# A change to a kernel

A Trainium2 kernel in raw Bass. Each change is traced through the code before it is run; then its result is given, and at the end why.

## The inputs

From the reference program:

~~~python
D_MODEL = 1024
BATCH = 1
SEQ = 512
DEPTH = 1
POOL_WINDOWS = (2, 4, 8, 16)
N_POOL_GROUPS = len(POOL_WINDOWS)
POOL_GROUP_DIM = D_MODEL // 8
POOL_WIDTH = N_POOL_GROUPS * POOL_GROUP_DIM
SSD_WIDTH = D_MODEL
SSD_HEAD_DIM = 64
SSD_HEADS = SSD_WIDTH // SSD_HEAD_DIM
SSD_GROUPS = 2
HEADS_PER_GROUP = SSD_HEADS // SSD_GROUPS
SSD_STATE = 128
SSD_CONV = 4
SSD_CHUNK = 128
CONV_DIM = SSD_WIDTH + 2 * SSD_GROUPS * SSD_STATE
MIX_WIDTH = POOL_WIDTH + SSD_WIDTH
IN_PROJ_DIM = POOL_WIDTH + SSD_WIDTH + CONV_DIM + SSD_HEADS
PEER_HEADS = 8
PEER_TOPK = 16
N_KEYS = 128
N_EXPERTS = N_KEYS * N_KEYS
D_KEY = 256
PEER_BLOCK = 128
N_MOD = 6
EPS = 1e-6
N_META = 16
CHUNK = 64
N_PAD = CHUNK - N_META
GLA_HEADS = 4
GLA_DK = 128
GLA_DV = 256
GLA_KEY = GLA_HEADS * GLA_DK
GLA_VAL = GLA_HEADS * GLA_DV
GATE_RANK = 16
GATE_TAU = 16.0
SSM_WIDTH = D_MODEL
SSM_GROUP = 16
SSM_GROUPS = SSM_WIDTH // SSM_GROUP
SSM_STATE = 64
D_FF = 4 * D_MODEL
Q_END = GLA_KEY
def setup_inputs(seed=0):
    out = dict(first_inputs(seed))
    for name, value in second_inputs(seed + 1).items():
        if name != "x":
            out[name + "_2"] = value
    return out
def setup_inputs(seed=0):
    import zlib
    import numpy as np
    out = dict(_drawn_inputs(seed))
    spreads = {}
    factors = {'norm_mix': 4.142,
     'norm_ffn': 4.466,
     'pool_b': 7.705,
     'conv_b': 4.951,
     'ssd_norm': 5.695,
     'a_re_2': 8.0,
     'b_re_2': 3.555,
     'b_im_2': 3.54,
     'c_re_2': 3.595,
     'c_im_2': 3.537,
     'b_glu_2': 4.681}
    for name, (base, spread) in spreads.items():
        noise = np.random.default_rng([zlib.crc32(name.encode()), seed]).standard_normal(out[name].shape)
        drawn = base * np.exp(spread * noise) if base else spread * noise
        out[name] = __import__('jax').numpy.asarray(drawn.astype(out[name].dtype))
    for name, factor in factors.items():
        out[name] = (out[name] * factor).astype(out[name].dtype)
    return out
~~~

## The kernel

This version passes the check below. Parts that the changes do not touch are left out, as marked.

~~~python
import numpy as np
from contextlib import ExitStack, contextmanager
import concourse.bass as bass
from concourse import mybir
F32 = mybir.dt.float32
F32R = mybir.dt.float32r
U32 = mybir.dt.uint32
ALU = mybir.AluOpType
ACT = mybir.ActivationFunctionType
AX = mybir.AxisListType
P = 128
D, T = 1024, 512
KT = D // P
EPS = 1e-6
POOL_G = 4
HEADS, HD = 16, 64
CH = 128
NCH = T // CH
PH, TOPK, NKEY = 8, 16, 128
SLOTS = PH * TOPK
META = 16
T2 = T + META
GLH, DV = 4, 256
GC = 64
GCH = [(0, META)] + [(META + GC * c, GC) for c in range(T // GC)]
S5G, S5H, S5N = 64, 16, 64
SB = 8
NB = T2 // SB
GP = P // S5H
ER = 4
EROUNDS = NKEY // ER
SPLIT_ORDER = [("d", 0), ("d", 1), ("u", 0), ("u", 1), ("d", 2), ("u", 2), ("d", 3), ("u", 3)]
CONST = {}
# ... lines 34 to 39 left out
NCONST = _at
PAR = {}
# ... lines 42 to 47 left out
NPAR = _at
TWO_PI = 2.0 * np.pi
MAGIC = 12582912.0
C1 = 6.28125
C2 = float(np.float32(TWO_PI - 6.28125))
PI_IN = 3.1415925
STAGES = {
# ... lines 55 to 58 left out
SPLIT = ("in2", "r2", "ogla", "glu", "out2", "ff1a", "ff2a", "ff1b", "ff2b")
NSLOT, SLOT = 4, 2048
SHARED = {
# ... lines 62 to 93 left out
PLACE = {}
# ... lines 95 to 97 left out
        assert _n not in PLACE
        PLACE[_n] = (_s, _at)
        _at += _w
class Sems:
    def __init__(self, nc, ctx):
        self.nc, self.ctx, self.made = nc, ctx, {}
    def __getitem__(self, name):
        name = PLACE.get(name, (name, 0))[0]
        if name not in self.made:
            self.made[name] = self.ctx.enter_context(self.nc.semaphore(name))
        return self.made[name]
    def base(self, name):
        return PLACE.get(name, (name, 0))[1]
FREE = "free"
class Turn:
    def __init__(self, eng, sems, own):
        self.eng, self.sems, self.own = eng, sems, own
        self.base, self.k, self.per, self.i = {}, {}, {}, None
    def do(self, ins, sem=None):
        if sem == FREE:
            return
        sem = sem or self.own
        later, sem = sem[0] == "~", sem.lstrip("~")
        ins.then_inc(self.sems[sem], 1)
        if self.i is None:
            self.base[sem] = self.base.get(sem, 0) + 1
            if later:
                return
            self.eng.wait_ge(self.sems[sem], self.sems.base(sem) + self.base[sem])
        else:
            self.k[sem] = self.k.get(sem, 0) + 1
            if later:
                return
            self.eng.wait_ge(self.sems[sem], self.i * self.per[sem] + (self.sems.base(sem) + self.base.get(sem, 0) + self.k[sem]))
    def wait(self, sem, value):
        self.eng.wait_ge(self.sems[sem], self.sems.base(sem) + value)
    @contextmanager
    def loop(self, n, **per):
        with self.eng.Fori(0, n) as i:
            self.i, self.per, self.k = i, per, {}
            yield i
            assert self.k == per, (self.k, per)
        self.i = None
        for sem, m in per.items():
            self.base[sem] = self.base.get(sem, 0) + m * n
def build(nc, io):
    ctx = ExitStack()
    with ctx:
        def sb(name, shape, dt=F32):
            return ctx.enter_context(nc.sbuf_tensor(name, shape, dt))
        S = Sems(nc, ctx)
        ARENA = 49408
        at = (nc.sbuf_base + 31) // 32 * 32
        A = nc.alloc_sbuf_tensor_at("arena", [P, ARENA], F32, offset=at)
        sb("fence", [P, ARENA + 8])
        PS = ctx.enter_context(nc.psum_tensor("psum", [P, 4096], F32))
        cst = sb("cst", [P, NCONST])
        par = sb("par", [P, NPAR])
        mod = sb("mod", [P, 48])
        gsc = sb("gsc", [P, 16])
        RS = sb("rs", [P, T2])
# ... lines 159 to 161 left out
        RING = 0
        X = NSLOT * SLOT
        XW = KT * T2
        H = X + XW
        R0 = H + XW
        def reg(off, n, parts=P):
            return A[0:parts, off:off + n]
        parts_r = {}
        def as_r(off, n, size, use="e"):
            for o in range(off, off + n, size):
                parts_r[use, o] = (size, nc.alloc_sbuf_tensor_at(f"{use}_r{o}", [P, size], F32R, offset=at + 4 * o))
        def rr(off, n, use="e"):
            o = max(o for w, o in parts_r if w == use and o <= off)
            assert off + n <= o + parts_r[use, o][0]
            return parts_r[use, o][1][:, off - o:off - o + n]
        def con(name, parts=P):
            a, w = CONST[name]
            return cst[0:parts, a:a + w]
        def pr(name, j=None):
            a, w = PAR[name]
            return par[:, a:a + w] if j is None else par[:, a + j:a + j + 1]
        def bank(b, w=512, parts=P):
            return PS[0:parts, b * 512:b * 512 + w]
        def pair(b, parts=P):
            return PS[0:parts, b * 1024:(b + 1) * 1024].rearrange("p (h x) -> p h x", h=2)[:, :, 0:T2 // 2]
        def halves(ap):
            return ap.rearrange("p (h x) -> p h x", h=2)
        def bc(ap, shape):
            return ap.broadcast_to(shape)
        ident = con("ident")
        ones = con("ones")
        causal = con("causal")
        XRAW = R0
        XRW = 4 + T
        CONV = XRAW + 12 * XRW
        Z = CONV + 12 * T
        YMIX = Z + 8 * T
        POOLU = YMIX + 12 * T
        PUW = 16 + T
        PTMP = POOLU + 4 * PUW
        SEL = PTMP + 2 * PUW
        XDTE = SEL + 2048
        CBM = XDTE + 3072
        assert CBM + 1024 <= ARENA
        XDT = XRAW
        MB_ = XRAW + 4096
        PWT = CBM + 1024
        assert PWT + 512 <= ARENA
        YTOK = POOLU
        HST = H
        BTOK = H + 3072
        ADA = POOLU
        CACT = YMIX
        DTB = YMIX + 4 * T
        QT = R0
        KEYS = QT + 16 * T
        SC = KEYS + 2048
        CAND = SC + 2048
        OH = CAND + 2048
        OH2 = OH + 2048
        PV = OH2 + 2048
        PUI = PV + 256
        PIF = PUI + 256
        TV = PIF + 256
        TU = TV + 128
        TF = TU + 3 * 128
        SELX = TF + 2 * 128
        GSTG = R0
        I1T, I2T, GT = X, X + T, X + 2 * T
        GB = 4
        OA, OB = RING + 4096, RING + 4096 + GB * 512
        YACC = R0
        GRING = YACC + 8 * T
        ACTB = GRING + ER * T
        WHI, WLO = ACTB + ER * T, ACTB + 2 * ER * T
        HHI = WLO + ER * T
        DHI, DLO = HHI + 8 * T, HHI + 8 * T + 2048
        UHI, ULO = DLO + 2048, DLO + 2048 + 4096
# ... lines 240 to 243 left out
        PROJ = R0
        PQ, PK, PVV, PU, PZG, PZS = (PROJ + T2 * n for n in (0, 4, 8, 16, 24, 32))
        TMP = PROJ + 40 * T2
        LA, DD, EE, QIN, KIN = (TMP + 4 * T2 * n for n in range(5))
        DEC = TMP + 20 * T2
        assert DEC + 36 <= ARENA
        KTOK, VTOK, ST, SM = DD, DD + 512, DD + 1536, LA
        RR = QIN
        UALL, YALL = PROJ, PROJ + 8 * T2
        Y8 = PROJ
        S5P = TMP
        WT, V9A, V9B, TT_, MSK = (S5P + 4096 + n for n in (0, 1152, 2304, 3456, 4480))
        WW, KALL = RING + 1024, RING + SLOT + 1024
        COS, SIN, SS, S2 = (S5P + 4096 + 5376 + 528 * n for n in range(4))
        RSX = COS
        assert S2 + 528 <= ARENA
        XN = H
        ANG, ANG2 = XN, XN + 528
        S5A = XN + 1056
        DT5, AR5, TH5, PH5, MG1, MG8, SN1, CS1, FR, FI = (S5A + 192 + 64 * n for n in range(10))
        BBP = S5A + 192 + 640
        LR, LI, LMG = BBP + 128, BBP + 128 + 576, RSX
        T5 = LI + 576
        assert T5 + 576 <= XN + XW
        FF, FFH = R0, R0 + 16 * T2
        ff = lambda m: (m % 4) * 4 * T2 + m // 4 * T2
        MO = R0 + 32 * T2
        XH1, XH2, XH3 = PZS, DD, R0 + 40 * T2
        for o_, size_, use_ in ((XN, T2, "l"), (XH3, T2, "l"), (XH1, T2, "p"), (XH2, XW, "p"), (PVV, T2, "p"),
                                (PU, T2, "p"), (PZG, T2, "p"), (FF, 4 * T2, "f")):
            as_r(o_, 32 * T2 if use_ == "f" else XW, size_, use_)
        for s_ in range(NSLOT):
            as_r(RING + s_ * SLOT + 1024, 1024, 1024, "l")
        MO2 = R0
        acol = small[:, 0:64]
        dtcol = small[:, 64:128]
        aend = small[:, 128:192]
        cdec = small[:, 192:256]
        eacs = small[:, 256:320]
        dtecol = small[:, 320:336]
        def wslot(s, kt, mcols=P):
            return reg(RING + s * SLOT, kt * mcols).rearrange("p (k m) -> p k m", k=kt)
# ... lines 286 to 299 left out
        def hi_lo(q):
            return RING + 2 * (q % 2) * SLOT + 1024, RING + (2 * (q % 2) + 1) * SLOT + 1024
        def load_split(sp, names):
            for name in names:
# ... lines 304 to 306 left out
                if first:
                    for s in range(NSLOT):
                        sp.dma_start(reg(RING + s * SLOT, 1024), src[s]).then_inc(S[f"w_in{s}"], 16)
                with sp.Fori(1 if first else 0, nt * parts // NSLOT) as i:
                    for s in range(NSLOT):
# ... lines 312 to 334 left out
        def rounds(i, m):
            return 0 if i is None else i * m
        def weights_hi(tn, name, i, v):
            parts = STAGES[name][2]
            s = v % NSLOT
            tn.wait(f"w_in{s}", rounds(i, 16 * parts) + 16 * (arr[name][s] + v // NSLOT + 1))
            tn.wait("unit_done", rounds(i, 4 * parts) + (units[name] + v - 1))
            tn.do(nc.scalar.activation(rr(hi_lo(v)[0], 1024, "l"), reg(RING + s * SLOT, 1024), ACT.Copy), "l_hi")
        def load_stage(sp, name):
# ... lines 344 to 347 left out
            if first:
                for s in range(NSLOT):
                    sp.dma_start(reg(RING + s * SLOT, n), src[s]).then_inc(S[f"w_in{s}"], 16)
            with sp.Fori(1 if first else 0, nt * parts // NSLOT) as i:
                for s in range(NSLOT):
# ... lines 353 to 372 left out
        def evacuate(tn, name, first, n, op, ahead=False):
            parts = STAGES[name][2]
            with tn.loop(n // 4, bank_free=4, **({"l_hi": 4} if ahead else {})) as i:
                for j in range(4):
                    tn.wait("unit_done", i * (4 * parts) + (units[name] + parts * (first + j + 1)))
                    op(j, i)
                    if ahead:
                        weights_hi(tn, name, i, first + j + 2)
        def ev(tn, name, first):
            tn.base["bank_free"] = 4 + tiles[name] + first
        def s5_count(i, u, m, c=0):
            return m * u + c if i is None else i * (2 * m) + (m * u + c)
        def s5_at(i, u, off, n):
            return A[:, off + n * u:off + n * (u + 1)] if i is None else A[:, bass.ds(i * (2 * n) + (off + n * u), n)]
        block = ctx.enter_context(nc.Block())
        @block.sync
        def _(sp):
            load_stage(sp, "in")
            load_stage(sp, "out")
            load_stage(sp, "query")
            def tile(src, i, r):
                return src[r] if i is None else src[bass.ds(i * ER + r, 1)].rearrange("o p n -> (o p) n")
            def load_down(i):
                for r in range(ER):
                    if i is not None:
                        sp.wait_ge(S["d_lo"], S.base("d_lo") + i * ER + (r - 3))
                    sp.dma_start(reg(RING + r * 1024, 1024), tile(io["down"], i, r)).then_inc(S[f"down_in{r}"], 16)
            def load_gates(i):
                for r in range(ER):
                    if i is not None:
                        sp.wait_ge(S["e_w"], S.base("e_w") + i * ER + (r - 3))
                    sp.dma_start(reg(GRING + r * T, T), tile(io["gates"], i, r)).then_inc(S[f"g_in{r}"], 16)
            def load_up(i):
                for r in range(ER):
                    if i is not None:
                        sp.wait_ge(S["u_lo"], S.base("u_lo") + i * ER + (r - 3))
                    sp.dma_start(reg(RING + 4096 + r * 1024, 1024), tile(io["up"], i, r)).then_inc(S[f"up_in{r}"], 16)
# ... lines 410 to 436 left out
        def _(pool):
            def alone(sem, value):
                pool.wait_ge(S["small_in"], 48)
                pool.wait_ge(S[sem], S.base(sem) + value)
# ... lines 441 to 470 left out
            def low(raw, hi, lo, ready, done, i, r):
                pool.wait_ge(S[ready], S.base(ready) + i * ER + (r + 1))
                nc.gpsimd.tensor_tensor(rr(lo, 1024), reg(raw, 1024), rr(hi, 1024).bitcast(F32), ALU.subtract)\
                    .then_inc(S[done], 1)
# ... lines 475 to 484 left out
            def lows(q, n):
                def one(i, q):
                    hi, lo = hi_lo(q)
                    pool.wait_ge(S["l_hi"], S.base("l_hi") + rounds(i, NSLOT) + (q + 1))
                    nc.gpsimd.tensor_tensor(rr(lo, 1024, "l"), reg(RING + q % NSLOT * SLOT, 1024),
                                            rr(hi, 1024, "l").bitcast(F32), ALU.subtract).then_inc(S["l_lo"], 1)
                if n >= NSLOT:
                    with pool.Fori(0, n // NSLOT) as i:
                        for s in range(NSLOT):
                            one(i, q + s)
                for s in range(n // NSLOT * NSLOT, n):
                    one(None, q + s)
# ... lines 497 to 513 left out
            for s in range(SB):
                pool.dma_start(yd[s], A[s * S5H:(s + 1) * S5H, YALL:YALL + S5G * NB]
                               .rearrange("p (g c) -> p g c", g=S5G)).then_inc(S["y_out"], 16)
            pool.wait_ge(S["y_out"], S.base("y_out") + 16 * SB)
            pool.dma_start(reg(Y8, 8 * T2).rearrange("p (t x) -> p t x", t=8),
                           io["y_d"].rearrange("t p x -> p t x")).then_inc(S["y8_in"], 16)
            lows(su["glu"], SPLITS - su["glu"])
            pool.wait_ge(S["fin"], S.base("fin") + 1)
            pool.dma_start(io["out"].rearrange("(k p) t -> p k t", p=P),
                           A[:, X:X + XW].rearrange("p (k t) -> p k t", k=KT)[:, :, META:T2]).then_inc(S["stored"], 16)
            pool.wait_ge(S["stored"], S.base("stored") + 16)
        @block.scalar
        def _(act):
# ... lines 527 to 529 left out
            def act_(out, in_, f, sem=None, **kw):
                do(sc.activation(out, in_, f, **kw), sem)
            def norm_root(out, src_bank, sem, scale=1.0 / D):
                act_(out, src_bank, ACT.Sqrt, sem, scale=scale, bias=EPS)
# ... lines 534 to 568 left out
            for h in range(HEADS):
                wait("seg", h + 1)
                m = reg(MB_ + (h % 2) * T, T)
                act_(m, m, ACT.Relu, scale=-1.0)
                act_(m, m, ACT.Exp, "dec_e", scale=-1.0)
            wait("yt_ready", 8)
            act_(reg(XRAW, 8 * T), reg(YMIX + 4 * T, 8 * T), ACT.Square, "sq2")
            wait("ss2", 1)
# ... lines 577 to 609 left out
                def gelu(r):
                    wait("e_u", i * ER + (r + 1))
                    wait("e_w", i * ER)
                    act_(reg(ACTB + r * T, T), bank(r), ACT.Gelu, "e_g")
# ... lines 614 to 656 left out
            def ev_u(j, i):
                dst = A[:, bass.ds(i * (4 * T2) + (PU + j * T2), T2)].rearrange("p (s c) -> p c s", s=SB)
                for h in range(2):
                    src = bank(2 * j + h, T2 // 2).rearrange("p (c s) -> p c s", s=SB)
                    act_(dst[:, h * NB // 2:(h + 1) * NB // 2, :], src, ACT.Copy, "bank_free" if h else None)
# ... lines 662 to 696 left out
            def s5_W():
                act_(reg(WW, 512), bank(0), ACT.Copy, "s5_W")
                act_(reg(WW + 512, 512), bank(1), ACT.Copy, "s5_W")
            def s5_part(i, u, more):
                wait("s5_Smm", s5_count(i, u, 1, 1))
                act_(halves(reg(SS, 528)), pair(3), ACT.Copy, "s5_S")
                wait("s5_Kmm", s5_count(i, u, 1, 1))
                wait("T_in", s5_count(i, u, 16 * SB))
                act_(reg(KALL, 512, 16), bank(2, 512, 16), ACT.Copy, "s5_K")
                act_(reg(KALL + 512, 512, 16), bank(3, 512, 16), ACT.Copy, "s5_K")
                wait("s5_ang", s5_count(i, u, 1, 1))
                act_(reg(SIN, 528), reg(ANG, 528), ACT.Sin, "s5_cs")
                act_(reg(COS, 528), reg(ANG2, 528), ACT.Sin, "s5_cs")
                if more:
                    wait("s5_Wmm", s5_count(i, u, 1, 2))
                    s5_W()
                wait("s5_ymm", s5_count(i, u, 1, 1))
                act_(halves(s5_at(i, u, YALL, 528)), pair(2), ACT.Copy, "s5_y")
# ... lines 715 to 745 left out
            def hidden(name, n=16):
                with tn.loop(n // 4, bank_free=4, l_hi=4) as i:
                    for j in range(4):
                        wait("unit_done", i * 4 + (units[name] + j + 1))
                        act_(halves(A[:, bass.ds(i * T2 + (FF + j * 4 * T2), T2)]), pair(j), ACT.Relu, "bank_free")
                        weights_hi(tn, name, i, j + 2)
# ... lines 752 to 773 left out
        def _(pe):
            mm = nc.tensor.matmul
            def w_(sem, v):
                pe.wait_ge(S[sem], S.base(sem) + v)
            def tok(off, w=T):
                return lambda k, c0, cw: A[:, off + k * w + c0:off + k * w + c0 + cw]
            def sumsq(src, n, w, out, sem, start=True):
                cols = [(0, w)] if w <= 512 else [(0, w // 2), (w // 2, w // 2)]
                for h, (c0, cw) in enumerate(cols):
                    for k in range(n):
                        last = mm(bank(out + h, cw), ones, reg(src + k * w + c0, cw), start=(k == 0), stop=(k == n - 1))
                last.then_inc(S[sem], 1)
            def drained(name):
                w_("bank_free", 4 + tiles[name] + STAGES[name][0])
            def T_(out, in_, n):
                return nc.tensor.transpose(out, in_, cst[0:n, 0:n])
            w_("small_in", 48)
            def ssd_diag(h):
                w_("mdec", h + 1)
                w_("xdt", 8)
                for c in range(NCH):
                    last = mm(bank(2 + c)[:, (h % 8) * HD:(h % 8 + 1) * HD], reg(MB_ + (h % 2) * T + c * CH, CH),
                              reg(XDT + c * 1024 + h * HD, HD), start=True, stop=True)
                last.then_inc(S["diag_mm"], 1)
# ... lines 798 to 877 left out
            def scores(tb):
                w_("sc_set", 4 * tb)
                for hh in range(16):
                    last = mm(bank(hh // 4)[:, (hh % 4) * P:(hh % 4 + 1) * P], reg(QT + hh * T + tb * P, P),
                              reg(KEYS + hh * P, P), start=True, stop=True)
                last.then_inc(S["sc_mm"], 1)
# ... lines 884 to 988 left out
            def s5_W():
                for g in range(GP):
                    last = T_(bank(g // 4)[:, (g % 4) * P:(g % 4 + 1) * P], reg(WT + g * P, P), P)
                last.then_inc(S["s5_Wmm"], 1)
            def s5_part(i, u, more):
                pe.wait_ge(S["s5_W"], S.base("s5_W") + s5_count(i, u, 2, 2))
                for g in range(GP):
                    uc = s5_at(i, u, UALL, GP * NB)[:, g * NB:(g + 1) * NB]
                    last = mm(bank(6 + g // 4)[:, (g % 4) * NB:(g % 4 + 1) * NB], reg(WW + g * P, P), uc,
                              start=True, stop=True)
                last.then_inc(S["s5_Smm"], 1)
                pe.wait_ge(S["s5_S"], S.base("s5_S") + s5_count(i, u, 1, 1))
                for h in range(2):
                    last = mm(bank(6 + h, 264), swap, reg(SS + h * 264, 264), start=True, stop=True)
                last.then_inc(S["s5_Zmm"], 1)
                v9 = (V9A, V9B)[u % 2]
                pe.wait_ge(S["s5_V9"], S.base("s5_V9") + s5_count(i, u, 1, 1))
                for g in range(GP):
                    last = mm(bank(2 + g // 4, 512, 16)[:, (g % 4) * P:(g % 4 + 1) * P], reg(BBP + g * 16, 16),
                              reg(v9 + g * 144, P), start=True, stop=True)
                last.then_inc(S["s5_Kmm"], 1)
                pe.wait_ge(S["s5_w"], S.base("s5_w") + s5_count(i, u, 1, 1))
                for h in range(2):
                    last = mm(bank(6 + h, 264), swap, reg(S2 + h * 264, 264), start=True, stop=True)
                last.then_inc(S["s5_Zmm"], 1)
                if more:
                    pe.wait_ge(S["s5_WT"], S.base("s5_WT") + s5_count(i, u, 1, 2))
                    s5_W()
                pe.wait_ge(S["s5_y"], S.base("s5_y") + s5_count(i, u, 1))
                pe.wait_ge(S["s5_H"], S.base("s5_H") + s5_count(i, u, 1, 1))
                pe.wait_ge(S["T_in"], S.base("T_in") + s5_count(i, u, 16 * SB, 16 * SB))
                for g in range(GP):
                    o = bank(4 + g // 4)[:, (g % 4) * NB:(g % 4 + 1) * NB]
                    uc = s5_at(i, u, UALL, GP * NB)[:, g * NB:(g + 1) * NB]
                    mm(o, reg(TT_ + g * P, P), uc, start=True, stop=False)
                    last = mm(o[:, 1:NB], reg(v9 + g * 144 + 16, P), reg(SS + g * NB, NB - 1), start=False, stop=True)
                last.then_inc(S["s5_ymm"], 1)
# ... lines 1026 to 1053 left out
        def _(dve):
# ... lines 1055 to 1057 left out
            def tt(out, a, b, op, sem=None):
                do(v.tensor_tensor(out, a, b, op), sem)
            def ts(out, a, s1, s2, op0, op1=None, sem=None):
                do(v.tensor_scalar(out, a, s1, s2, op0, op1) if op1 is not None else
                   v.tensor_scalar(out, a, s1, s2, op0), sem)
            def stt(out, a, s, b, op0, op1, sem=None):
                do(v.scalar_tensor_tensor(out, a, s, b, op0, op1), sem)
            def three(off, a, b=None):
                return reg(off, a * b).rearrange("p (a b) -> p a b", a=a)
            v.memset(tick[:, 0:1], 0.0).then_inc(S["bank_free"], 4)
            v.memset(tick[:, 1:2], 0.0).then_inc(S["g_mm"], GB)
            v.memset(tick[:, 2:3], 0.0).then_inc(S["g_evac"], GB)
            v.memset(tick[:, 3:4], 0.0).then_inc(S["e_acc"], 4)
            tn.base["e_acc"] = 4
            for m in range(12):
# ... lines 1073 to 1075 left out
            def mod_row(n):
                wait(f"ada_in{n % 8}", 16 * (n // 8 + 1))
                do(v.tensor_tensor_reduce(out=reg(CACT + 1024, D), in0=reg(ADA + (n % 8) * 1024, D), in1=reg(CACT, D),
                                          scale=1.0, scalar=0.0, op0=ALU.mult, op1=ALU.add,
                                          accum_out=mod[:, n:n + 1]), "mod_done")
            for n in range(16):
                mod_row(n)
            b_ada = pr("b_ada")
            tt(mod[:, 0:16], mod[:, 0:16], b_ada[:, 0:16], ALU.add)
            stt(gsc[:, 0:8], mod[:, 8:16], 1.0, pr("norm_mix"), ALU.add, ALU.mult)
            wait("rt1", 1)
            do(v.reciprocal(RS[:, 0:T], RS[:, 0:T]))
            wait("ss1", 1)
            def modulated(out, src, shift0, sem):
                for k in range(KT):
                    stt(reg(out + k * T, T), reg(src + k * T, T), gsc[:, k:k + 1], RS[:, 0:T], ALU.mult, ALU.mult)
                    ts(reg(out + k * T, T), reg(out + k * T, T), mod[:, shift0 + k:shift0 + k + 1], None, ALU.add,
                       sem=sem)
            modulated(H, X, 0, "h_ready")
            for n in range(16, 48):
                mod_row(n)
            tt(mod[:, 16:48], mod[:, 16:48], b_ada[:, 16:48], ALU.add)
            for m in range(4):
                do(v.memset(reg(POOLU + m * PUW, 16), 0.0))
            for m in range(2):
                do(v.memset(reg(PTMP + m * PUW, 16), 0.0))
            for m in range(12):
                wait("bank_free", 4 + tiles["in"] + m + 1)
                cw = PAR["conv_w"][0] + 4 * m
                src = XRAW + m * XRW + 1
                out = reg(CONV + m * T, T)
                ts(out, reg(src, T), par[:, cw:cw + 1], None, ALU.mult)
                for k in range(1, 4):
                    stt(out, reg(src + k, T), par[:, cw + k:cw + k + 1], out, ALU.mult, ALU.add,
# ... lines 1110 to 1139 left out
            stt(dt_, dtx, 0.0, dacs, ALU.max, ALU.add)
            ts(small[0:16, 324:325], small[0:16, 323:324], -1.0, None, ALU.mult)
            ts(dtx, dt_, small[0:16, 324:325], None, ALU.mult)
            do(v.tensor_tensor_scan(dacs, con("mask128", 16), dtx, 0.0, ALU.mult, ALU.add), "acs")
            ends = dacs.rearrange("p (c l) -> p c l", c=NCH)[:, :, CH - 1:CH].rearrange("p c o -> p (c o)")
            tt(small[0:16, 0:64].rearrange("p (h c) -> p h c", h=16),
               bc(cst[0:16, 0:16].unsqueeze(2), [16, 16, NCH]), bc(ends.unsqueeze(1), [16, 16, NCH]), ALU.mult, "aend_x")
            wait("acol_mm", 1)
            do(v.tensor_copy(small[:, 0:192], bank(6)[:, 0:192]), "acol_set")
            def cols(ap16, w):
                return bc(ap16.unsqueeze(2), [P, ap16.shape[1], w])
            for c in range(NCH):
                for b in range(2):
                    wait("xs_mm", 2 * c + b + 1)
                    tt(reg(XDT + c * 1024 + b * 512, 512).rearrange("p (h d) -> p h d", h=8),
                       bank(b).rearrange("p (h d) -> p h d", h=8),
                       cols(dtcol[:, c * 16 + b * 8:c * 16 + b * 8 + 8], HD), ALU.mult, "xdt")
            ae = aend.rearrange("p (h c) -> p h c", h=16)
            for c in range(3):
                tt(dtecol, ae[:, :, c:c + 1].rearrange("p h c -> p (h c)"), acol[:, c * 16:(c + 1) * 16], ALU.subtract,
                   "dte_x")
                wait("dte", c + 1)
                tt(reg(XDTE + c * 1024, 1024).rearrange("p (h d) -> p h d", h=16),
                   reg(XDT + c * 1024, 1024).rearrange("p (h d) -> p h d", h=16), cols(dtecol, HD), ALU.mult, "xdte")
            for g in range(2):
                wait("cb_mm", g + 1)
                tt(three(CBM + g * 512, 4, P), bank(2 + g).rearrange("p (c l) -> p c l", c=4),
                   bc(causal.unsqueeze(1), [P, 4, P]), ALU.mult, "cbm")
            wait("cdec", 1)
            cd = cdec.rearrange("p (h c) -> p h c", h=16)
            for c in range(3):
                for g in range(2):
                    wait("st_mm", 2 * c + g + 1)
                    hs = reg(HST + c * 1024 + g * 512, 512)
                    if c == 0:
                        do(v.tensor_copy(hs, bank(4 + g)), "hst")
                    else:
                        dk = cd[:, g * 8:(g + 1) * 8, c:c + 1].rearrange("p h c -> p (h c)")
                        tt(hs.rearrange("p (h d) -> p h d", h=8),
                           reg(HST + (c - 1) * 1024 + g * 512, 512).rearrange("p (h d) -> p h d", h=8),
                           cols(dk, HD), ALU.mult)
                        tt(hs, hs, bank(4 + g), ALU.add, "hst")
            ac3 = acol.rearrange("p (c h) -> p c h", c=4)
            wait("eacs", 1)
            for g in range(2):
                for h in range(8 * g, 8 * g + 9):
                    if h < 8 * g + 8:
                        wait("row_mm", h + 1)
                        if h >= 2:
                            wait("diag_mm", h - 1)
                        m = reg(MB_ + (h % 2) * T, T).rearrange("p (c l) -> p c l", c=4)
                        tt(m, bank(h % 2).rearrange("p (c l) -> p c l", c=4),
                           bc(ac3[:, :, h:h + 1], [P, 4, P]), ALU.subtract, "seg")
                    if h > 8 * g:
                        wait("dec_e", h)
                        m = reg(MB_ + ((h - 1) % 2) * T, T)
                        tt(m, m, reg(CBM + g * 512, 512), ALU.mult, "mdec")
                wait("diag_mm", 8 * (g + 1))
                for c in range(NCH):
                    y = reg(YTOK + c * 512, 512)
                    if c == 0:
                        if g:
                            wait("yt_mm", 4)
                        do(v.tensor_copy(y, bank(2)), "ytok")
                    else:
                        wait("yoff_mm", 3 * g + c)
                        tt(y.rearrange("p (h d) -> p h d", h=8), bank(6).rearrange("p (h d) -> p h d", h=8),
                           cols(eacs[:, c * 16 + 8 * g:c * 16 + 8 * g + 8], HD), ALU.mult, "yoff")
                        tt(y, y, bank(2 + c), ALU.add, "ytok")
                for m in range(4):
                    k = 4 * g + m
                    wait("yt_mm", k + 1)
                    y = reg(YMIX + (4 + k) * T, T)
                    stt(y, reg(CONV + k * T, T), pr("d_skip", k), bank(m % 2), ALU.mult, ALU.add)
                    tt(y, y, reg(Z + k * T, T), ALU.mult, "yt_ready")
            wait("rt2", 1)
            do(v.reciprocal(RS[:, 0:T], RS[:, 0:T]))
            for k in range(KT):
                y = reg(YMIX + (4 + k) * T, T)
                stt(y, y, pr("ssd_norm", k), RS[:, 0:T], ALU.mult, ALU.mult, "~ymix" if k < 7 else "ymix")
            for g in range(POOL_G):
                wait("pool_mm", g + 1)
                ts(reg(YMIX + g * T, T), bank(2 * (g % 2)), pr("pool_b", g), pr("pool_scale", g), ALU.add, ALU.mult,
                   "pool_out")
            ev(tn, "out", 0)
            evacuate(tn, "out", 0, 8, lambda j, i: stt(
                A[:, bass.ds(i * (4 * T) + (X + j * T), T)], bank(2 * j), mod[:, bass.ds(i * 4 + (16 + j), 1)],
                A[:, bass.ds(i * (4 * T) + (X + j * T), T)], ALU.mult, ALU.add, "bank_free"))
            do(v.memset(tick[:, 4:5], 0.0), "x1_ready")
            stt(gsc[:, 0:8], mod[:, 32:40], 1.0, pr("norm_ffn"), ALU.add, ALU.mult)
            wait("rt3", 1)
            do(v.reciprocal(RS[:, 0:T], RS[:, 0:T]))
            modulated(H, X, 24, "h2_ready")
            def top16(rows, vals, idx, sem):
                def each(f, sem=None):
                    for n, s in enumerate(rows):
                        v0, v1 = reg(vals + n * 16, 8), reg(vals + n * 16 + 8, 8)
                        u0, u1 = (reg(idx + n * 16 + m, 8).bitcast(U32) for m in (0, 8))
                        do(f(s, v0, v1, u0, u1), sem if n == len(rows) - 1 else FREE)
                each(lambda s, v0, v1, u0, u1: v.max(v0, s))
                each(lambda s, v0, v1, u0, u1: v.max_index(u0, v0, s))
                each(lambda s, v0, v1, u0, u1: v.match_replace(s, v0, s, -3.0e38))
                each(lambda s, v0, v1, u0, u1: v.max(v1, s))
                each(lambda s, v0, v1, u0, u1: v.max_index(u1, v1, s), sem)
# ... lines 1244 to 1288 left out
            for k in range(0, 8 * T, 2 * T):
                do(v.tensor_copy(rr(HHI + k, 2 * T), reg(H + k, 2 * T)))
                tt(rr(H + k, 2 * T), reg(H + k, 2 * T), rr(HHI + k, 2 * T).bitcast(F32), ALU.subtract,
                   "hsplit" if k == 6 * T else FREE)
            do(v.memset(reg(YACC, 8 * T), 0.0))
            with tn.loop(EROUNDS, dve_own=2 * ER, e_w=ER, e_acc=8) as i:
                for r in range(ER):
                    wait(f"g_in{r}", i * 16 + 16)
                    wait("e_g", i * ER + (r + 1))
                    if r == 0:
                        wait("e_y", i * 8)
                    a_ = reg(ACTB + r * T, T)
                    tt(a_, a_, reg(GRING + r * T, T), ALU.mult)
                    do(v.tensor_copy(rr(WHI + r * T, T), a_))
                    tt(rr(WLO + r * T, T), a_, rr(WHI + r * T, T).bitcast(F32), ALU.subtract, "e_w")
                for d in range(KT):
                    wait("e_y", i * 8 + (d + 1))
                    tt(reg(YACC + d * T, T), reg(YACC + d * T, T), bank(4 + d % 4), ALU.add, "e_acc")
            wait("unspilled", 16)
            for k in range(KT):
                y = reg(YACC + k * T, T)
                stt(y, y, mod[:, 40 + k:41 + k], reg(X + k * T, T), ALU.mult, ALU.add,
                    "~xf_ready" if k < 7 else "xf_ready")
            wait("rt4", 1)
            do(v.reciprocal(RS[:, 0:T], RS[:, 0:T]))
            for k in range(KT):
                stt(reg(X + k * T2 + META, T), reg(YACC + k * T, T), pr("norm_final", k), RS[:, 0:T], ALU.mult, ALU.mult,
                    "~h2in" if k < 7 else "h2in")
            def norm2(src, gname, sem, rt, out=XN):
                wait(rt, 1)
                do(v.reciprocal(RS[:, 0:T2], RS[:, 0:T2]))
                for k in range(KT):
                    stt(reg(out + k * T2, T2), reg(src + k * T2, T2), pr(gname, k), RS[:, 0:T2], ALU.mult, ALU.mult,
                        ("~" + sem if k < 7 else sem) if sem else (FREE if k < 7 else None))
            wait("meta_in", 16)
            norm2(X, "g_mix_pre", "xn_ready", "rt5")
            def in_parts(src, hi, sem, use="p", use_hi="l", before=None):
                for k in range(KT):
                    do(v.tensor_copy(rr(hi + k * T2, T2, use_hi), reg(src + k * T2, T2)), FREE if k < 7 else None)
                if before:
                    wait(before, 1)
                for k in range(KT):
                    tt(rr(src + k * T2, T2, use), reg(src + k * T2, T2), rr(hi + k * T2, T2, use_hi).bitcast(F32),
                       ALU.subtract, FREE if k < 7 else sem)
# ... lines 1333 to 1403 left out
            do(v.memset(reg(TT_, 1024), 0.0), "ogla_out")
            def reduced(x, t, n):
                ts(t, x, 1.0 / TWO_PI, MAGIC, ALU.mult, ALU.add)
                ts(t, t, MAGIC, None, ALU.subtract)
                stt(x, t, -C1, x, ALU.mult, ALU.add)
                stt(x, t, -C2, x, ALU.mult, ALU.add)
                ts(x, x, -PI_IN, PI_IN, ALU.max, ALU.min)
# ... lines 1411 to 1454 left out
            PB, QB, PC, QC = (S5P + 1024 * n for n in range(4))
# ... lines 1456 to 1461 left out
            tt(b3(V9A), b3(QB), f3(FI), ALU.mult)
            tt(b3(PB), b3(PB), f3(FR), ALU.mult)
            tt(b3(QB), b3(QB), f3(FR), ALU.mult)
            tt(reg(PB, 1024), reg(PB, 1024), reg(V9A, 1024), ALU.add)
            tt(reg(QB, 1024), reg(QB, 1024), reg(WT, 1024), ALU.subtract)
            def outer(out, l, b, n, sem=None):
                for g in range(GP):
                    tt(out[:, g], bc(l[:, g, 0:n].unsqueeze(2), [P, n, S5H]), bc(b[:, g, :].unsqueeze(1), [P, n, S5H]),
                       ALU.mult, sem if g == GP - 1 else FREE)
            def part(i, u, off, n):
                return s5_at(i, u, off, n).rearrange("p (g h) -> p g h", g=GP)
            def gsh(off, n):
                return reg(off, n * P).rearrange("p (g s h) -> p g s h", g=GP, s=n)
            def s5_WT(i, u):
                tmp = (V9A, V9B)[u % 2]
                outer(gsh(WT, SB), part(i, u, LR, 72), part(i, u, PB, 128), SB)
                outer(gsh(tmp, SB), part(i, u, LI, 72), part(i, u, QB, 128), SB)
                tt(reg(WT, 1024), reg(WT, 1024), reg(tmp, 1024), ALU.add, "s5_WT")
            def s5_tables(i, u):
                v9 = (V9A, V9B)[u % 2]
                wait("s5_Wmm", s5_count(i, u, 1, 1))
                outer(gsh(v9, SB + 1), part(i, u, LR, 72), part(i, u, PC, 128), SB + 1, FREE)
                do(v.tensor_copy(reg(BBP, 128), s5_at(i, u, PB, 128)), FREE)
                outer(gsh(WT, SB + 1), part(i, u, LI, 72), part(i, u, QC, 128), SB + 1)
                tt(reg(v9, 1152), reg(v9, 1152), reg(WT, 1152), ALU.add, "s5_V9")
                tt(three(ANG, GP, NB), bc(con("cidx").unsqueeze(1), [P, GP, NB]),
                   bc(s5_at(i, u, PH5, 8).unsqueeze(2), [P, GP, NB]), ALU.mult)
                ts(reg(ANG2, 528), reg(ANG, 528), np.pi / 2, None, ALU.add)
                reduced(reg(ANG, 528), reg(T5, 528), 528)
                reduced(reg(ANG2, 528), reg(T5, 528), 528)
                do(v.memset(tick[:, 4:5], 0.0), "s5_ang")
                tt(three(MSK, GP, NB), bc(con("cmask").unsqueeze(1), [P, GP, NB]),
                   bc(s5_at(i, u, MG8, 8).unsqueeze(2), [P, GP, NB]), ALU.mult)
            def s5_part(i, u, more):
                wait("s5_cs", s5_count(i, u, 2, 2))
                wait("s5_S", s5_count(i, u, 1, 1))
                wait("s5_Zmm", s5_count(i, u, 2, 1))
                tt(reg(SS, 528), reg(SS, 528), reg(COS, 528), ALU.mult, FREE)
                tt(halves(reg(S2, 528)), halves(reg(SIN, 528)), pair(3), ALU.mult)
                tt(reg(SS, 528), reg(SS, 528), reg(S2, 528), ALU.add)
                do(v.tensor_tensor_scan(reg(S2, 528), reg(MSK, 528), reg(SS, 528), 0.0, ALU.mult, ALU.add), "s5_w")
                if more:
                    s5_WT(i, u + 1)
                wait("s5_Zmm", s5_count(i, u, 2, 2))
                tt(reg(SS, 528), reg(S2, 528), reg(COS, 528), ALU.mult, FREE)
                tt(halves(reg(T5, 528)), halves(reg(SIN, 528)), pair(3), ALU.mult)
                tt(reg(SS, 528), reg(SS, 528), reg(T5, 528), ALU.subtract, "s5_H")
                if more:
                    s5_tables(i, u + 1)
            s5_WT(None, 0)
            s5_tables(None, 0)
            with tn.loop(3, dve_own=38, s5_WT=2, s5_ang=2, s5_V9=2, s5_w=2, s5_H=2) as i:
                s5_part(i, 0, True)
                s5_part(i, 1, True)
            s5_part(None, 6, True)
            s5_part(None, 7, False)
            wait("y8_in", 16)
            for m in range(8):
                y = reg(Y8 + m * T2, T2)
                stt(y, reg(PU + m * T2, T2), pr("d_skip_2", m), y, ALU.mult, ALU.add, "~s5_out")
            wait("gs", 8)
            in_parts(PU, XH3, "gs_split")
            wait("bank_free", 4 + tiles["glu"] + 16)
            tt(reg(Y8, XW), reg(Y8, XW), reg(YALL, XW), ALU.mult)
            tt(reg(Y8, XW), reg(Y8, XW), reg(PZS, XW), ALU.mult)
            tt(reg(PZG, XW), reg(PZG, XW), reg(Y8, XW), ALU.add)
            in_parts(PZG, XH3, "mixed")
            def residual(src, gname, rt, sem):
                wait(rt, 1)
                do(v.reciprocal(RS[:, 0:T2], RS[:, 0:T2]))
                for k in range(KT):
                    s = reg(src + k * T2, T2)
                    stt(s, s, pr(gname, k), RS[:, 0:T2], ALU.mult, ALU.mult, FREE if k < 7 else None)
                for k in range(KT):
                    tt(reg(X + k * T2, T2), reg(X + k * T2, T2), reg(src + k * T2, T2), ALU.add, "~" + sem if k < 7 else sem)
# ... lines 1537 to 1550 left out
            def add_mo(j, i):
                o = halves(A[:, bass.ds(i * (4 * T2) + (MO + j * T2), T2)])
                tt(o, o, pair(j), ALU.add, "bank_free")
# ... lines 1554 to 1560 left out
    def put(name, a):
        o, w = CONST[name]
        c[:, o:o + w] = a
# ... lines 1564 to 1586 left out
def tiled(w, kt=8):
    K, M = w.shape
    return np.ascontiguousarray(w.reshape(K // (kt * P), kt, P, M // P, P).transpose(3, 0, 2, 1, 4)
                                .reshape(M // P * (K // (kt * P)), P, kt * P))
def feat(v):
    return v.reshape(-1, P).T
def kernel(**inp):
# ... lines 1594 to 1646 left out
    io = {n: nc.dram_tensor(f"in_{n}", a.shape, F32, kind="ExternalInput").ap() for n, a in arr.items()}
    io["out"] = nc.dram_tensor("out_0", (D, T), F32, kind="ExternalOutput").ap()
    for n, shape in (("gates", (NKEY, P, T)), ("spill", (P, KT * T)), ("u_d", (8, P, T2)), ("y_d", (8, P, T2))):
        io[n] = nc.dram_tensor(f"scratch_{n}", shape, F32, kind="Internal").ap()
# ... lines 1651 to 1654 left out
~~~

## The check

Each version is built for the chip and then run in the instruction-level simulator with its race detector on. The run must end, and the outputs must be finite and agree with the reference within bounds. A version can fail by a data race, a semaphore race, a deadlock, NaN or inf, wrong values, a read of memory that it has not written, or a refusal by the build. The simulator fills memory that was never written with NaN and refuses most reads of bytes that still belong to an earlier tile. The race detector takes semaphore waits and drains, with what follows from them, as order. Queue order serves between TensorE's matmuls and transposes, except in the row-tile case below; on another engine it does not order a compute instruction's write after an earlier compute instruction's read, whatever the distance. It also counts as data races, when nothing orders them, two engines on one PSUM bank and 32-partition quadrant, reads included; two matmuls from different row tiles of one tiling mode into one bank and quadrant; and two Pool instructions in which different Q7 cores both read or both write the same 16 partitions, the cores being counted from each operand's start partition. A wait on an engine's compute instruction covers its earlier compute instructions. Most reads of SBUF or PSUM bytes last written under another tensor's name are refused, padding included.

## Change 1, to the kernel above

~~~diff
--- before.py
+++ after.py
@@ -264,7 +264,7 @@
         BBP = S5A + 192 + 640
         LR, LI, LMG = BBP + 128, BBP + 128 + 576, RSX
         T5 = LI + 576
-        assert T5 + 576 <= XN + XW
+        assert T5 + 1056 <= XN + XW and ANG2 == ANG + 528
         FF, FFH = R0, R0 + 16 * T2
         ff = lambda m: (m % 4) * 4 * T2 + m // 4 * T2
         MO = R0 + 32 * T2
@@ -1088,9 +1088,13 @@
             wait("ss1", 1)
             def modulated(out, src, shift0, sem):
                 for k in range(KT):
-                    stt(reg(out + k * T, T), reg(src + k * T, T), gsc[:, k:k + 1], RS[:, 0:T], ALU.mult, ALU.mult)
-                    ts(reg(out + k * T, T), reg(out + k * T, T), mod[:, shift0 + k:shift0 + k + 1], None, ALU.add,
-                       sem=sem)
+                    stt(reg(out + k * T, T), reg(src + k * T, T), gsc[:, k:k + 1], RS[:, 0:T], ALU.mult, ALU.mult,
+                        FREE if k % 2 == 0 else None)
+                    if k % 2 == 0:
+                        continue
+                    for k in (k - 1, k):
+                        ts(reg(out + k * T, T), reg(out + k * T, T), mod[:, shift0 + k:shift0 + k + 1], None, ALU.add,
+                           sem=sem if k == 7 else "~" + sem)
             modulated(H, X, 0, "h_ready")
             for n in range(16, 48):
                 mod_row(n)
@@ -1153,7 +1157,7 @@
                     wait("xs_mm", 2 * c + b + 1)
                     tt(reg(XDT + c * 1024 + b * 512, 512).rearrange("p (h d) -> p h d", h=8),
                        bank(b).rearrange("p (h d) -> p h d", h=8),
-                       cols(dtcol[:, c * 16 + b * 8:c * 16 + b * 8 + 8], HD), ALU.mult, "xdt")
+                       cols(dtcol[:, c * 16 + b * 8:c * 16 + b * 8 + 8], HD), ALU.mult, "~xdt" if 2 * c + b < 7 else "xdt")
             ae = aend.rearrange("p (h c) -> p h c", h=16)
             for c in range(3):
                 tt(dtecol, ae[:, :, c:c + 1].rearrange("p h c -> p (h c)"), acol[:, c * 16:(c + 1) * 16], ALU.subtract,
@@ -1164,7 +1168,7 @@
             for g in range(2):
                 wait("cb_mm", g + 1)
                 tt(three(CBM + g * 512, 4, P), bank(2 + g).rearrange("p (c l) -> p c l", c=4),
-                   bc(causal.unsqueeze(1), [P, 4, P]), ALU.mult, "cbm")
+                   bc(causal.unsqueeze(1), [P, 4, P]), ALU.mult, "~cbm")
             wait("cdec", 1)
             cd = cdec.rearrange("p (h c) -> p h c", h=16)
             for c in range(3):
@@ -1189,29 +1193,29 @@
                             wait("diag_mm", h - 1)
                         m = reg(MB_ + (h % 2) * T, T).rearrange("p (c l) -> p c l", c=4)
                         tt(m, bank(h % 2).rearrange("p (c l) -> p c l", c=4),
-                           bc(ac3[:, :, h:h + 1], [P, 4, P]), ALU.subtract, "seg")
+                           bc(ac3[:, :, h:h + 1], [P, 4, P]), ALU.subtract, "~seg")
                     if h > 8 * g:
                         wait("dec_e", h)
                         m = reg(MB_ + ((h - 1) % 2) * T, T)
-                        tt(m, m, reg(CBM + g * 512, 512), ALU.mult, "mdec")
+                        tt(m, m, reg(CBM + g * 512, 512), ALU.mult, "~mdec")
                 wait("diag_mm", 8 * (g + 1))
                 for c in range(NCH):
                     y = reg(YTOK + c * 512, 512)
                     if c == 0:
                         if g:
                             wait("yt_mm", 4)
-                        do(v.tensor_copy(y, bank(2)), "ytok")
+                        do(v.tensor_copy(y, bank(2)), "~ytok")
                     else:
                         wait("yoff_mm", 3 * g + c)
                         tt(y.rearrange("p (h d) -> p h d", h=8), bank(6).rearrange("p (h d) -> p h d", h=8),
                            cols(eacs[:, c * 16 + 8 * g:c * 16 + 8 * g + 8], HD), ALU.mult, "yoff")
-                        tt(y, y, bank(2 + c), ALU.add, "ytok")
+                        tt(y, y, bank(2 + c), ALU.add, "~ytok")
                 for m in range(4):
                     k = 4 * g + m
                     wait("yt_mm", k + 1)
                     y = reg(YMIX + (4 + k) * T, T)
                     stt(y, reg(CONV + k * T, T), pr("d_skip", k), bank(m % 2), ALU.mult, ALU.add)
-                    tt(y, y, reg(Z + k * T, T), ALU.mult, "yt_ready")
+                    tt(y, y, reg(Z + k * T, T), ALU.mult, "~yt_ready" if k < 7 else "yt_ready")
             wait("rt2", 1)
             do(v.reciprocal(RS[:, 0:T], RS[:, 0:T]))
             for k in range(KT):
@@ -1303,7 +1307,7 @@
                     tt(rr(WLO + r * T, T), a_, rr(WHI + r * T, T).bitcast(F32), ALU.subtract, "e_w")
                 for d in range(KT):
                     wait("e_y", i * 8 + (d + 1))
-                    tt(reg(YACC + d * T, T), reg(YACC + d * T, T), bank(4 + d % 4), ALU.add, "e_acc")
+                    tt(reg(YACC + d * T, T), reg(YACC + d * T, T), bank(4 + d % 4), ALU.add, "~e_acc")
             wait("unspilled", 16)
             for k in range(KT):
                 y = reg(YACC + k * T, T)
@@ -1474,7 +1478,7 @@
                 return reg(off, n * P).rearrange("p (g s h) -> p g s h", g=GP, s=n)
             def s5_WT(i, u):
                 tmp = (V9A, V9B)[u % 2]
-                outer(gsh(WT, SB), part(i, u, LR, 72), part(i, u, PB, 128), SB)
+                outer(gsh(WT, SB), part(i, u, LR, 72), part(i, u, PB, 128), SB, FREE)
                 outer(gsh(tmp, SB), part(i, u, LI, 72), part(i, u, QB, 128), SB)
                 tt(reg(WT, 1024), reg(WT, 1024), reg(tmp, 1024), ALU.add, "s5_WT")
             def s5_tables(i, u):
@@ -1487,8 +1491,7 @@
                 tt(three(ANG, GP, NB), bc(con("cidx").unsqueeze(1), [P, GP, NB]),
                    bc(s5_at(i, u, PH5, 8).unsqueeze(2), [P, GP, NB]), ALU.mult)
                 ts(reg(ANG2, 528), reg(ANG, 528), np.pi / 2, None, ALU.add)
-                reduced(reg(ANG, 528), reg(T5, 528), 528)
-                reduced(reg(ANG2, 528), reg(T5, 528), 528)
+                reduced(reg(ANG, 1056), reg(T5, 1056), 1056)
                 do(v.memset(tick[:, 4:5], 0.0), "s5_ang")
                 tt(three(MSK, GP, NB), bc(con("cmask").unsqueeze(1), [P, GP, NB]),
                    bc(s5_at(i, u, MG8, 8).unsqueeze(2), [P, GP, NB]), ALU.mult)
@@ -1510,7 +1513,7 @@
                     s5_tables(i, u + 1)
             s5_WT(None, 0)
             s5_tables(None, 0)
-            with tn.loop(3, dve_own=38, s5_WT=2, s5_ang=2, s5_V9=2, s5_w=2, s5_H=2) as i:
+            with tn.loop(3, dve_own=26, s5_WT=2, s5_ang=2, s5_V9=2, s5_w=2, s5_H=2) as i:
                 s5_part(i, 0, True)
                 s5_part(i, 1, True)
             s5_part(None, 6, True)
~~~

### Trace

1. Hunks in order.
 - The `T5` assert now asks for `T5 + 1056 <= XN + XW` and `ANG2 == ANG + 528`.
 - `modulated` pairs its k values: the even `stt` is FREE, the odd one waits, and the two `ts` carry "~" except at k=7. It touches H, X, `h_ready` and `h2_ready`.
 - `xdt` waits only at the eighth increment (XDT, banks 0 and 1).
 - `cbm`, `seg`, `mdec` and `ytok` lose their own wait (CBM, MB_, YTOK, PSUM banks); `yt_ready` waits only at k=7.
 - `e_acc` loses its own wait (YACC, banks 4-7).
 - The first `outer` of `s5_WT` is FREE.
 - The two `reduced` calls of 528 columns become one of 1056 (ANG, ANG2, T5).
 - The loop count `dve_own` goes from 38 to 26.

2. Space for T5. S5A = XN+1056, BBP = S5A+832 = XN+1888, LR = XN+2016, LI = XN+2592, T5 = XN+3168. Then T5+1056 = XN+4224, and XW = 8*528 = 4224. The assert holds with equality. ANG2 is `XN + 528` and ANG is XN, so the second condition holds too. The new bytes XN+3696 to XN+4224 are written by `ts(t, x, ...)` before any read of t. The setup lines that might use that tail are partly left out.

3. `modulated`. For k=0 the `stt` is FREE and `continue` follows. For k=1 the `stt` increments `dve_own` and waits, which covers the k=0 one. The tuple `(k - 1, k)` is built before k is rebound, so the `ts` run for 0 and 1, in place, on finished bytes. The outer `for` then sets k=2. The eight increments remain, and k=7 waits for all eight. No later `stt` writes an earlier pair's columns. Closed by the odd `stt`'s wait.

4. `xdt`. Each of the eight writes goes to its own 512 columns of XDT. The only DVE reader, the `xdte` multiply, follows the wait at 2*3+1 = 7. `dte_x` writes `small[:, 320:336]`, which is apart from the `dtcol` 64:128 that is being read. Closed.

5. `cbm`. Who orders CBM before `tt(m, m, reg(CBM + g * 512, 512), ...)`? The `hst` copies between them keep their waits, and a wait on a later DVE instruction covers the earlier ones. Closed by `do(v.tensor_copy(hs, bank(4 + g)), "hst")`.

6. `seg` and `mdec`. At h=0 `seg` writes slot 0. At h=1 `seg` writes slot 1, then `wait("dec_e", 1)` precedes the in-place multiply of slot 0; ScalarE had waited on `seg` 1, so the chain reaches the write. At h=2 `wait("diag_mm", 1)` precedes the new write of slot 0. The PE ran `w_("mdec", h + 1)` for head 0, so the earlier multiply is finished as well. At h=8 of group 0 only the multiply of head 7 runs, behind `dec_e` 8. In group 1, h=8 waits `diag_mm` 7, which covers head 6, the last user of slot 0. At h=16 `dec_e` 16 serves head 15. All closed.

7. `ytok`. The four y blocks are distinct. In c=1..3 the product into y waits through "yoff" before the in-place add of `bank(2 + c)`. Group 1 rewrites block 0 only after `yt_mm` 4, whose transposes need every c of group 0 and hence its `ytok` increments; the PE's own wait lines there are left out. The `yt` loop's `stt` still waits on `dve_own`, so each `tt(y, y, Z)` reads finished data. k=7 waits before what follows. Closed.

8. The S5 loop count. In one part: two own waits before the scan; `s5_WT` now one; one for T5 after the second swap; the tables give one for `outer` into WT, one for ANG, one for ANG2, five for `reduced` and one for MSK, which is nine. The sum is 2+1+1+9 = 13, times two is 26. The old sum was 19 times two, 38. `assert self.k == per` holds. "~" items are still counted before the return, so `e_acc=8` holds too.

9. `s5_WT` and `reduced`. The second `outer` waits on its last g, which covers the FREE first one before the sum into WT. `reduced` runs behind the waits of the ANG and ANG2 writes; its five instructions each wait. ScalarE's earlier Sin reads of both angles are behind `wait("s5_cs", ...)` in `s5_part`. Legal SBUF operands of unit step; closed.

10. `e_acc` inside the loop. In round i, d=0..7 each read and write their own YACC block. In round i+1 the next access to block 0 comes after the first `tt(a_, ...)`, which waits on `dve_own`, and after the `e_w` waits. That covers the whole previous round, so rounds 0, 15 and 30 all hand over cleanly. Banks are released to the PE by the increments, which remain.

11. `e_acc` after the last round, i=31. The next DVE lines are `wait("unspilled", 16)` and `stt(y, y, mod[...], reg(X + k * T, T), ...)` with y = YACC block k, read and written, under "~xf_ready" for k<7. Does anything order these after the last eight adds? The last DVE self-wait is `e_w` of r=3, before the adds. The add for d=7 waits `e_y` for d=7; bank 7 was last read by d=3, so the PE's reuse of it can only bring order up to d=3. Blocks 4-7 get nothing from there. The `stt` for k=0..3 do not wait either, so at k=4 the `stt` writes block 4 after the d=4 add read and wrote it.

12. Can `unspilled` close it? Its DMA and whatever it waits for are among lines left out. It refills X, where printed lines place I1T, I2T and GT; YACC at R0 = 16640 up to 20736 does not touch X at 8192 to 12416. Nothing printed makes the refill depend on the final adds, and the old self-wait on `e_acc` did not need it to. The check states that outside TensorE queue order does not order a compute instruction's write after an earlier compute instruction's read. The Trainium skill's Vector engine page also says its drain does not make a same-engine read after write safe. On the printed lines this stays open.

13. Weighing. Every other removed wait is replaced by a later wait or a round trip through another engine. The one left bare is YACC blocks 4-7 between the final `e_acc` adds and the residual `stt`. It would be met as a data race on every schedule, unless the unseen refill waits for the last `e_acc`. The forecast is a data race there.

Verdict before the run: it fails with a data race (chance of passing: 27 in 100).

### Result

The version failed with a data race.

~~~text
RaceCondition: Single-core race (core 0)
READ(arena_49) without proper synchronization with prior op WRITE(arena_49) which is DVE instruction #1945, but this READ is only synchronized with DVE instructions through #1944.
Prior Instruction I-9473 : DVE TensorTensor wait:S[pe_4]>=R[DVE_tmp_9470] out=[dt.float32@arena_49_set+18688:[[49408, 128], [1, 512]]] in=[dt.float32@arena_49_set+18688:[[49408, 128], [1, 512]], dt.float32@psum_set+2048:[[4096, 128], [1, 512]]] op=AluOpType.add  update:S[e_acc]++1
Current Instruction I-9493 : DVE TensorScalarPtr out=[dt.float32@arena_49_set+18688:[[49408, 128], [1, 512]]] in=[dt.float32@arena_49_set+18688:[[49408, 128], [1, 512]], dt.float32@mod_set+44:[[48, 128], [1, 1]], dt.float32@arena_49_set+10240:[[49408, 128], [1, 512]]] op0=AluOpType.mult reverse0=False op1=AluOpType.add reverse1=False apply_transpose=False is_tensor_scalar_addr=False is_scalar_tensor_tensor=True is_tensor_tensor_scan=False negate_second_output=False  update:S[dve_events]++1
~~~

## Trying a fix

Step 11 found this: arena offset 18688 is YACC block 4, the add I-9473 is d=4, and the residual I-9493 is k=4, ordered only through #1944, the d=3 add. One wait for the loop's final `e_acc` count covers all eight adds, leaving the rounds unwaited.

~~~diff
--- before.py
+++ after.py
@@ -1309,4 +1309,5 @@
                     wait("e_y", i * 8 + (d + 1))
                     tt(reg(YACC + d * T, T), reg(YACC + d * T, T), bank(4 + d % 4), ALU.add, "~e_acc")
+            wait("e_acc", tn.base["e_acc"])
             wait("unspilled", 16)
             for k in range(KT):
~~~

After the loop `tn.base["e_acc"]` is 4 + 8 * 32 = 260, exactly what the initial memset and the adds deliver, so the wait ends and orders every block before the residual. No loop count changes. The remaining risk is later: the 1056-column `reduced` fills `T5` up to the end of XN, and left-out lines might still use that tail. The printed S5 waits close the rest, so passing is likely. Chance of passing: 88 in 100.

The patched version passed the check.

The run confirms that one wait after the loop orders all eight final adds before the residual `stt`s; it was not run on a chip. The patch cures the fault and leaves every "~e_acc" in the loop. The forecast's worry about the `T5` tail was a guess at left-out lines, and the run met no fault there.

## Why change 1 failed

The deciding rule comes from the check: outside TensorE, queue order alone does not order these instructions, and a wait on an engine's compute instruction covers its earlier compute instructions. Before the change each add's own `e_acc` wait supplied that order.

The Trainium skill's Vector engine page measured stale reads between consecutive instructions and found that one intervening DVE op removes them. Here seven lie between (d=5 to 7, k=0 to 3), so on a chip likely no stale read would show.

The trace in hindsight. Steps 11 and 12 decided it. Step 11 picked the pair exactly and saw that the order reaches d=3 only. Step 11's bank reuse and step 12's refill rested on left-out lines. The first result settles the doubt left in step 12: `unspilled` does not order the final adds from d=4 on. The patched version keeps every removed wait of change 1 removed, the `e_acc` ones inside the loop included, so step 10's handover between rounds holds for this check, and so do the other removals, taken together.

To carry over. When a wait is dropped from instructions in a loop, check the code after the last trip too: find which wait or drain orders the final ones before the next instruction that reads or overwrites their bytes.
